# A change to a kernel

A Trainium2 kernel in Tile for eight cores. Each change is traced through the code before it is run; then its result is given, and at the end why.

## The inputs

From the reference program:

~~~python
D_MODEL = 1024
BATCH = 1
SEQ = 1024
DEPTH = 1
CHUNK = 64
BLOCK_Q = 128
SB_HEADS = 8
SB_HEAD_DIM = 64
SB_WIDTH = SB_HEADS * SB_HEAD_DIM
DIFF_HEADS = 4
DIFF_HEAD_DIM = 64
DIFF_WIDTH = DIFF_HEADS * 2 * DIFF_HEAD_DIM
REL_BUCKETS = 32
REL_MAX_DIST = 128
D_FF = 4 * D_MODEL
N_BRANCHES = 2
IN_COLS = 3 * SB_WIDTH + 3 * DIFF_WIDTH + N_BRANCHES * D_MODEL
NORM_EPS = 1e-6
kernel_name = "hybrid_stickbreak_diffattn_block"
_drawn_inputs = setup_float32
def setup_float32(seed: int = 0) -> dict:
    key = jax.random.key(0)
    ks = jax.random.split(key, 20)
    f32 = jnp.float32
    def w(k, shape, fan_in):
        return jax.random.normal(k, shape, f32) * (fan_in ** -0.5)
    def gain(k, shape):
        return 1.0 + 0.02 * jax.random.normal(k, shape, f32)
    return {
        "x": jax.random.normal(ks[0], (BATCH, SEQ, D_MODEL), f32),
        "w_in": w(ks[1], (DEPTH, D_MODEL, IN_COLS), D_MODEL),
        "w_sb_out": w(ks[2], (DEPTH, SB_WIDTH, D_MODEL), SB_WIDTH),
        "w_diff_out": w(ks[3], (DEPTH, DIFF_WIDTH, D_MODEL), DIFF_WIDTH),
        "w_o": w(ks[4], (DEPTH, D_MODEL, D_MODEL), D_MODEL),
        "lambda_q1": 0.1 * jax.random.normal(ks[5], (DEPTH, DIFF_HEAD_DIM), f32),
        "lambda_k1": 0.1 * jax.random.normal(ks[6], (DEPTH, DIFF_HEAD_DIM), f32),
        "lambda_q2": 0.1 * jax.random.normal(ks[7], (DEPTH, DIFF_HEAD_DIM), f32),
        "lambda_k2": 0.1 * jax.random.normal(ks[8], (DEPTH, DIFF_HEAD_DIM), f32),
        "w_subln": gain(ks[9], (DEPTH, 2 * DIFF_HEAD_DIM)),
        "rel_bias": 0.5 * jax.random.normal(ks[10], (REL_BUCKETS, DIFF_HEADS), f32),
        "g_pre_mix": gain(ks[11], (DEPTH, D_MODEL)),
        "g_post_mix": gain(ks[12], (DEPTH, D_MODEL)),
        "g_pre_mlp": gain(ks[13], (DEPTH, D_MODEL)),
        "g_post_mlp": gain(ks[14], (DEPTH, D_MODEL)),
        "w_up": w(ks[15], (DEPTH, D_MODEL, D_FF), D_MODEL),
        "w_down": w(ks[16], (DEPTH, D_FF, D_MODEL), D_FF),
    }
def setup_float32(seed=0):
    import zlib
    import numpy as np
    out = dict(_drawn_inputs(seed))
    spreads = {}
    factors = {'lambda_q1': 64.0,
     'w_subln': 4.401,
     'g_post_mix': 10.551,
     'g_pre_mlp': 12.679,
     'g_post_mlp': 18.233}
    for name, (base, spread) in spreads.items():
        noise = np.random.default_rng([zlib.crc32(name.encode()), seed]).standard_normal(out[name].shape)
        drawn = base * np.exp(spread * noise) if base else spread * noise
        out[name] = __import__('jax').numpy.asarray(drawn.astype(out[name].dtype))
    for name, factor in factors.items():
        out[name] = (out[name] * factor).astype(out[name].dtype)
    return out
def setup_inputs():
    return {k: jnp.asarray(v).astype(jnp.bfloat16) for k, v in setup_float32(0).items()}
~~~

## The kernel

This version passes the check below. Parts that the changes do not touch are left out, as marked.

~~~python
import contextlib
import concourse.bass as bass
import concourse.tile as tile
from concourse import mybir
from concourse.libnrt import PhysicalAddress
from concourse.replica_groups import get_dma_mask_from_physical, logical_to_physical_core_id
F32 = mybir.dt.float32
BF = mybir.dt.bfloat16
AF = mybir.ActivationFunctionType
OP = mybir.AluOpType
AX = mybir.AxisListType
POOL = mybir.EngineType.Pool
ALL = [list(range(8))]
EPS = 1e-6
STARTS = [0, 1, 2, 3, 4, 5, 6, 7, 8, 12, 16, 23, 32, 46, 64, 91]
def input_shard_spec():
    return {
        "x": (None, ("core_a", "core_b", "hbm"), None),
        "rel_bias": (None, ("core_a", "core_b")),
        "w_up": (None, None, "hbm"),
        "w_down": (None, "hbm", None),
    }
def route(arm, rank):
# ... lines 24 to 26 left out
    return dict(pid=pa.pnc, routing_id=pa.rid, dma_engine_mask=mask), bin(mask).count("1")
def kernel(tc, ins, outs):
    nc = tc.nc
    out = outs[0]
    x = ins["x"]
    w_in = ins["w_in"]
# ... lines 33 to 35 left out
    with st:
        cst = st.enter_context(tc.sbuf_pool(name="cst", bufs=1))
        sm = st.enter_context(tc.sbuf_pool(name="sm", bufs=2))
        early = contextlib.ExitStack()
        wk = early.enter_context(tc.sbuf_pool(name="wk", bufs=2))
        ps = st.enter_context(tc.psum_pool(name="ps", bufs=1))
        dram = st.enter_context(tc.tile_pool(name="dram", bufs=1, space=bass.MemoryType.DRAM))
        def bank(shape, dt, name):
            return ps.tile(shape, dt, name=name, tag="bank", bufs=7)
# ... lines 45 to 51 left out
        dve.memset(epsc[:], EPS)
        xown = cst.tile([128, 1024], BF, name="xown")
        nc.sync.dma_start(out=xown[:], in_=x[0, :, :])
        gcol = cst.tile([17, 128], BF, name="gcol")
        nc.sync.dma_start(out=gcol[0:8, :], in_=ins["g_pre_mix"][0, :].rearrange("(k p) -> k p", p=128))
        nc.sync.dma_start(out=gcol[8:16, :], in_=ins["g_pre_mlp"][0, :].rearrange("(k p) -> k p", p=128))
        nc.sync.dma_start(out=gcol[16:17, :], in_=ins["w_subln"][0:1, :])
        pid = nc.partition_id()
        wA = cst.tile([128, 8, 128], BF, name="wA")
        wB = cst.tile([128, 8, 128], BF, name="wB")
        wV = cst.tile([128, 8, 128], BF, name="wV")
        def wcols(off, n):
# ... lines 64 to 73 stand in the diff
        wo = cst.tile([128, 8, 1024], BF, name="wo")
        wup = cst.tile([128, 8, 2048], BF, name="wup")
        gpostB = cst.tile([128, 1024], BF, name="gpostB")
        gpmB = cst.tile([128, 1024], BF, name="gpmB")
        lams = []
        for n in ("lambda_q1", "lambda_k1", "lambda_q2", "lambda_k2"):
            lt = cst.tile([128, 64], BF, name="l_" + n)
            lams.append((lt, ins[n][0:1, :].to_broadcast([128, 64])))
        queue = []
        paced = []
        def sync_dep(a, b):
            tc.add_manual_dep(a.ins, b.ins.name, mybir.DependencyInfo(mybir.DependencyClass.Sync, mybir.DependencyReason.DATA), reason="pace")
        def pload(dst, src, first=None):
            d = nc.sync.dma_start(out=dst, in_=src)
            if first is not None:
                sync_dep(d, first)
            if paced:
                tc.add_manual_dep(d.ins, paced[-1].ins.name, mybir.DependencyInfo(mybir.DependencyClass.NoSync, mybir.DependencyReason.DATA), reason="order")
            if len(paced) >= 3:
                sync_dep(d, paced[-3])
            paced.append(d)
            return d
# ... lines 96 to 114 stand in the diff
        nones = cst.tile([128, 128], BF, name="nones")
        pool.memset(nones[:], -1.0)
# ... lines 117 to 123 stand in the diff
            wb = bank([128, 512], F32, "wb")
            for _ in range(n):
                pe.matmul(wb[:], lhsT=zb[:, 0:128], rhs=zb[:], start=True, stop=True)
        qTs = cst.tile([128, 1024], BF, name="qTs")
        qTd = cst.tile([128, 1024], BF, name="qTd")
        dve.memset(qTs[64:128, :], 0.0)
        dve.memset(qTd[0:64, :], 0.0)
        kT = cst.tile([128, 1024], BF, name="kT")
        V = cst.tile([128, 3, 8, 64], BF, name="V")
        lcum = cst.tile([128, 1024], BF, name="lcum")
        dve.memset(lcum[:], 0.0)
        yps = ps.tile([128, 8, 64], F32, name="yps", tag="acc", bufs=1)
        def rms_rstd(ss, scale, name, bias=None, w=1):
            r = sm.tile([128, w], F32, name=name)
            act.activation(r[:], ss, AF.Ln, scale=scale, bias=epsc[:] if bias is None else bias)
            act.activation(r[:], r[:], AF.Exp, scale=-0.5)
# ... lines 140 to 145 left out
        warm(5)
        junk = wk.tile([128, 1024], BF, name="P", bufs=3)
        act.activation(junk[:], xown[:], AF.Square, accum_out=ss[:])
        r = rms_rstd(ss[:], 1.0 / 1024, "rstd")
        pt = [bank([128, n, 128], BF, "pt") for n in (4, 4)]
        gps = bank([128, 32], BF, "gps")
        for k in range(8):
            pe.transpose(pt[k // 4][:, k % 4, :], xown[:, 128 * k:128 * k + 128], ident[:])
            if k == 2:
                pe.transpose(gps[:, 0:17], gcol[:], ident[0:17, 0:17])
        gT = cst.tile([128, 17], BF, name="gT")
        dve.tensor_copy(gT[:], gps[:, 0:17])
        gTf = cst.tile([128, 16], F32, name="gTf")
# ... lines 159 to 185 stand in the diff
            dve.tensor_copy(tabf[:], tab0[:])
            dve.tensor_scalar(tab[:], tabf[:], tabf[0:1, 15:16], None, OP.subtract)
            gvec = cst.tile([1, 384], BF, name="gvec")
            dve.memset(gvec[:], 0.0)
            for b in range(16):
                lo = STARTS[b]
                hi = STARTS[b + 1] - 1 if b < 15 else 255
                if b < 15:
                    dve.tensor_copy(gvec[0:1, 255 - hi:255 - lo + 1], tab[0:1, b:b + 1].to_broadcast([1, hi - lo + 1]))
# ... lines 195 to 200 stand in the diff
            gap = gd[:]
            nc.gpsimd.dma_start(out=brev[:], in_=bass.AP(gap.tensor, gap.offset, [[1, 128], [1, 256]]))
            pool.memset(brev[64:128, 192:256], -1.0e30)
# ... lines 204 to 210 stand in the diff
        PRI = {
            ('qk', 0): -0.28, ('v', 0): -0.12, ('g', 0): 1.15, ('qk', 1): -0.37, ('v', 1): -0.31, ('g', 1): 0.75,
            ('qk', 2): -0.69, ('v', 2): -0.04, ('g', 2): 1.19, ('qk', 3): -0.59, ('v', 3): 0.46, ('g', 3): 1.6,
            ('df', 0): 0.56, ('sb', 0, 0): 0.53, ('sb', 0, 1): 0.52, ('df', 1): 0.43, ('sb', 1, 0): 0.5, ('sb', 1, 1): 0.49,
            ('df', 2): 0.54, ('sb', 2, 0): 0.47, ('sb', 2, 1): 0.49, ('df', 3): 0.54, ('sb', 3, 0): -0.31, ('sb', 3, 1): 0.24,
            ('df', 4): 0.75, ('sb', 4, 0): 14.78, ('sb', 4, 1): -0.13, ('df', 5): 0.44, ('sb', 5, 0): 13.36, ('sb', 5, 1): -0.39,
            ('df', 6): 0.26, ('sb', 6, 0): 8.72, ('sb', 6, 1): -0.35, ('df', 7): 0.13, ('sb', 7, 0): 10.8, ('sb', 7, 1): -0.32,
            'lam': 1.22, 'so': 1.29, 'vx': 0.72, 'm': 12.58, 'lc': 0.43, ('dd', 7): 0,
            ('dd', 4): 0, ('pt', 3): 1, ('lcp', 3, 0): 1, 'rl': 0.7, ('dd', 0): 1, ('lcp', 3, 1): 1,
            ('dd', 1): 1, ('dd', 2): 1, ('pt', 0): 0, ('pt', 2): 1, ('pt', 1): 0, ('lcp', 2, 1): 0,
            ('dd', 3): 0, ('lcp', 5, 1): 0, ('pt', 4): 0, ('lcp', 1, 0): 1, ('lcp', 2, 0): 0, ('dd', 6): 0,
# ... lines 222 to 226 left out
        done = {}
        units = []
        last = {}
        def op(eng, cost, need=(), alloc=None, free=None, sets=(), lat=0.25):
            return dict(eng=eng, cost=cost, need=need, alloc=alloc or {}, free=free or {}, sets=sets, lat=lat)
        def add(name, gen, t=0.0):
            units.append([PRI.get(name, 0.0), gen, next(gen), t])
        def run_units():
            while units:
                best = None
                for u in units:
                    o = u[2]
                    if any(k not in done for k in o["need"]) or any(len(slots[r]) < n for r, n in o["alloc"].items()):
                        continue
                    t = max([u[3], FREE.get(o["eng"], 0.0)] + [done[k] for k in o["need"]])
                    for r, n in o["alloc"].items():
# ... lines 243 to 249 left out
                for r, n in o["alloc"].items():
# ... lines 251 to 256 left out
                for k in o["sets"]:
                    done[k] = end + o["lat"]
                try:
                    u[2] = next(u[1])
                    u[3] = end + (0.12 if u[2]["eng"] == o["eng"] else o["lat"])
                except StopIteration:
                    units.remove(u)
        PC = 0.0005
        def AC(n):
            return 0.07 + 0.00083 * n
        def DC(n):
# ... lines 268 to 281 stand in the diff
            def v2(tile_, lo):
                return tile_[lo:lo + 64, c0:c0 + 256].rearrange("p (t c) -> p t c", t=2)
            yield op("dve", DC(256), sets=[("q", 2 * p), ("q", 2 * p + 1)])
            dve.scalar_tensor_tensor(v2(qTs, 0), pq[0:64], 0.125, rs[0:64], OP.mult, OP.mult)
            yield op("dve", DC(256), sets=[("k", 2 * p), ("k", 2 * p + 1)])
            dve.tensor_tensor(kT[:, c0:c0 + 256].rearrange("p (t c) -> p t c", t=2), pk, rs, OP.mult)
# ... lines 288 to 312 stand in the diff
            if PRI.get(("lcp", j, c), 0) > 0:
                yield op("pool", 0.15 + 0.0019 * n, need=need, sets=[("lc", j, c)])
                pool.tensor_tensor(lcum[:, lo:hi], lcum[:, lo:hi], L[:, :n], OP.add)
            else:
                yield op("dve", 0.07 + 0.00055 * n, need=need, sets=[("lc", j, c)])
                dve.tensor_tensor(lcum[:, lo:hi], lcum[:, lo:hi], L[:, :n], OP.add)
        def u_stick(j, c):
            lo, hi = max(128 * j, 512 * c), 512 * c + 512
            n = hi - lo
            qn = [("q", t) for t in range(lo // 128, hi // 128)]
            diag = lo == 128 * j
            yield op("pe", (n + 128 * diag) * PC, need=[("k", j)] + qn, alloc={"bank": 1, "sb": 1})
            z = bank([128, 512], F32, "z")
            pe.matmul(z[:, :n], lhsT=kT[:, 128 * j:128 * j + 128], rhs=qTs[:, lo:hi], start=True, stop=True)
            if diag:
                pe.matmul(z[:, 0:128], lhsT=ident[:], rhs=nmask[:], start=False, stop=True, skip_group_check=True)
            yield op("act", AC(n))
            e = wk.tile([128, 512], F32, name="e", bufs=6)
            act.activation(e[:, :n], z[:, :n], AF.Exp)
            yield op("act", AC(n), sets=[("ln", j, c)])
            last["ln"] = act.activation(e[:, :n], e[:, :n], AF.Ln, bias=1.0)
            yield op("dve", DC(n))
            L = wk.tile([128, 512], BF, name="L", bufs=6)
            dve.scalar_tensor_tensor(L[:, :n], z[:, :n], 20.0, e[:, :n], OP.max, OP.min)
            yield op("pe", n * PC)
            pe.matmul(z[:, :n], lhsT=ntri[:], rhs=L[:, :n], start=False, stop=True, skip_group_check=True)
            if j < 4 * c + 3:
                yield op("pe", n * PC, need=[("lc", j + 1, c)], sets=[("o1", j, c)])
                pe.matmul(z[:, :n], lhsT=nones[:], rhs=lcum[:, lo:hi], start=False, stop=True, skip_group_check=True)
            else:
                done[("o1", j, c)] = 0.0
            if j > 0:
                add("lc", u_lcum(j, c, L, lo, hi), FREE["pe"])
            yield op("act", AC(n), free={"bank": 1})
            w = wk.tile([128, 512], BF, name="w", bufs=6)
            act.activation(w[:, :n], z[:, :n], AF.Exp)
            first = (j, c) == (7, 1)
            yield op("pe", n // 128 * 64 * PC, need=[("v", j)] + ([] if first else [("pv", 7, 1)]), sets=[("pv", j, c)], free={"sb": 1})
            for a in range(n // 128):
                t = lo // 128 + a
                pe.matmul(yps[:, t, :], lhsT=w[:, 128 * a:128 * a + 128], rhs=V[:, 0, j, :], start=first, stop=(j == 0), skip_group_check=True)
        dsend = cst.tile([128, 8, 128], BF, name="dsend")
        def u_diff(t):
# ... lines 356 to 359 left out
            for i, (a, b) in enumerate(cks):
                yield op("pe", (b - a + 128) * PC, need=[("qd", t), ("bias",)] + [("k", j) for j in range(a // 128, b // 128)] + ([("s", t + 1)] if t < 7 else []), alloc={"bank": 1, "df": 1} if i == 0 else {"bank": 1}, sets=[("s", t)] if i == nc_ - 1 else [])
                s_ = bank([128, 512], F32, "s_")
                ss_.append(s_)
                pe.matmul(s_[:, :b - a], lhsT=qTd[:, 128 * t:128 * t + 128], rhs=kT[:, a:b], start=True, stop=True)
                for o in range(2):
                    kt = t - 1 + o
                    if a <= 128 * kt < b:
                        pe.matmul(s_[:, 128 * kt - a:128 * kt - a + 128], lhsT=jrev[:], rhs=brev[:, 128 * o:128 * o + 128], start=False, stop=True, skip_group_check=True)
            nm = sm.tile([128, 2], F32, name="nm", bufs=4)
            for i, (a, b) in enumerate(cks):
# ... lines 371 to 375 left out
            P = wk.tile([128, 1024], BF, name="P", bufs=3)
            l = sm.tile([128, 2], F32, name="l", bufs=4)
            rl = sm.tile([128, 1], F32, name="rl", bufs=4)
            for i, (a, b) in enumerate(cks):
                yield op("act", AC(b - a) + 0.1, free={"bank": 1})
                act.activation(P[:, a:b], ss_[i][:, :b - a], AF.Exp, bias=nm[:, 0:1], accum_out=l[:, i:i + 1])
            add("rl", u_recip(t, l, rl, nc_), FREE["act"] + 0.2)
            yield op("pe", nk * PC, alloc={"bank": 1})
# ... lines 384 to 387 left out
            PT = wk.tile([128, 8, 128], BF, name="PT", bufs=3)
            if PRI.get(("pt", t), 0) > 0:
                yield op("act", AC(nk), free={"bank": 1})
                act.activation(PT[:, 0:t + 1, :], tp[:, 0:t + 1, :], AF.Copy)
# ... lines 392 to 394 left out
            yield op("pe", nk * PC, need=[("vd",)], alloc={"bank": 1})
# ... lines 396 to 398 left out
            if PRI.get(("dd", t), 0) > 0:
                yield op("act", 0.2, need=[("rl", t)], free={"bank": 1, "df": 1}, sets=[("d", t)])
                act.activation(dsend[:, t, :], o_[:], AF.Copy, scale=rl[:])
            else:
                yield op("dve", 0.22, need=[("rl", t)], free={"bank": 1, "df": 1}, sets=[("d", t)])
                dve.tensor_scalar(dsend[:, t, :], o_[:], rl[:], None, OP.mult)
        def u_recip(t, l, rl, nc_):
            yield op("dve", 0.14 if nc_ == 2 else 0.07, sets=[("rl", t)])
            if nc_ == 2:
                dve.tensor_tensor(l[:, 0:1], l[:, 0:1], l[:, 1:2], OP.add)
            dve.reciprocal(rl[:], l[:, 0:1])
# ... lines 410 to 416 stand in the diff
                for k in range(8):
                    pe.matmul(pg[:, m, :], lhsT=wG[:, k, c:c + 128], rhs=hown[:, k, :], start=(k == 0), stop=(k == 7))
            eg = wk.tile([128, 512], F32, name="e", bufs=6)[:].rearrange("p (m c) -> p m c", m=4)
            yield op("act", AC(512), free={"bank": 1})
            act.activation(eg, pg[:], AF.Exp, scale=-1.0)
            yield op("act", AC(512))
            act.activation(eg, eg, AF.Ln, bias=1.0)
            yield op("act", AC(512), sets=[("g", g)])
            act.activation(sg[:, 4 * g:4 * g + 4, :], eg, AF.Exp, scale=-1.0)
        ysend = cst.tile([128, 8, 64], BF, name="ysend")
# ... lines 427 to 440 stand in the diff
            for a in range(4):
                tpyi = pe.transpose(tpy[:, a, :], yr[:, a, :], ident[:])
            arrived(tpyi)
            yield op("dve", 0.34, free={"bank": 1})
            dve.tensor_copy(yT[:], tpy[:])
            for hh in range(2):
                yield op("pe", 2048 * PC, need=[("g", hh)], alloc={"bank": 1})
                psb = bank([128, 4, 128], F32, "psb")
                for nt in range(4):
                    for k in range(4):
                        c = 128 * (4 * hh + nt)
                        pe.matmul(psb[:, nt, :], lhsT=wsb[:, k, c:c + 128], rhs=yT[:, k, :], start=(k == 0), stop=(k == 3))
                yield op("dve", DC(512), free={"bank": 1}, sets=[("t1", hh)])
                sl = slice(4 * hh, 4 * hh + 4)
# ... lines 455 to 468 stand in the diff
                yield op("dve", 0.42, need=[("lam",)])
                ydi = dve.scalar_tensor_tensor(yd[:, :, 64 * o:64 * o + 64], dr[:, :, 1, 64 - 64 * o:128 - 64 * o], neglam[:], dr[:, :, 0, 64 * o:64 * o + 64], OP.mult, OP.add)
            arrived(ydi)
            ydq = wk.tile([128, 512], F32, name="e", bufs=6)[:].rearrange("p (h c) -> p h c", h=4)
            dss = wk.tile([128, 4], F32, name="dss", bufs=1)
            yield op("dve", 0.7, sets=[("dss",)])
            dve.tensor_tensor(ydq[:, 2:4, :], yd[:, 2:4, :], yd[:, 2:4, :], OP.mult)
            dve.tensor_reduce(dss[:, 2:4], ydq[:, 2:4, :], AX.X, OP.add)
            yield op("act", 0.9)
            for h in range(2):
                act.activation(ydq[:, h, :], yd[:, h, :], AF.Square, accum_out=dss[:, h:h + 1])
            drs = rms_rstd(dss[:], 1.0 / 128, "drs", w=4)
            ydn = wk.tile([128, 4, 128], BF, name="ydn", bufs=1)
            yield op("dve", 0.48, sets=[("ydn",)])
            dve.tensor_tensor(ydn[:, 1:4, :], yd[:, 1:4, :], drs[:, 1:4].unsqueeze(2).to_broadcast([128, 3, 128]), OP.mult)
            yield op("act", 0.2)
            act.activation(ydn[:, 0, :], yd[:, 0, :], AF.Copy, scale=drs[:, 0:1])
            ydT = wk.tile([128, 4, 128], BF, name="ydT", bufs=1)
            tpd = []
            for h in range(2):
                yield op("pe", 0.13, alloc={"bank": 1})
                tpd.append(bank([128, 2, 128], BF, "tpd"))
# ... lines 491 to 493 left out
            act.activation(ydT[:, 0:2, :], tpd[0][:], AF.Copy, scale=subw[:])
            yield op("dve", 0.3, free={"bank": 1})
            dve.tensor_scalar(ydT[:, 2:4, :], tpd[1][:], subw[:], None, OP.mult)
            for q_ in range(4):
                yield op("pe", 1024 * PC, alloc={"bank": 1})
                pdf = bank([128, 2, 128], F32, "pdf")
                for nn in range(2):
                    nt = 2 * q_ + nn
                    for k in range(4):
                        pe.matmul(pdf[:, nn, :], lhsT=wdf[:, k, 128 * nt:128 * nt + 128], rhs=ydT[:, k, :], start=(k == 0), stop=(k == 3))
                add("m", u_merge(q_, pdf), FREE["pe"] + 0.2)
        def u_merge(q_, pdf):
            sl = slice(2 * q_, 2 * q_ + 2)
            yield op("dve", 0.34, need=[("g", 2 + q_ // 2)], free={"bank": 1})
            dve.tensor_tensor(mT[:, sl, :], sg[:, 8 + 2 * q_:10 + 2 * q_, :], pdf[:], OP.mult)
            yield op("dve", 0.21, need=[("t1", q_ // 2)])
            dve.tensor_tensor(mT[:, sl, :], mT[:, sl, :], t1[:, sl, :], OP.add)
        def u_lam():
            lsum = wk.tile([128, 2], F32, name="lsum", bufs=1)
            lj = wk.tile([128, 64], F32, name="lj", bufs=1)
            for i in range(2):
                yield op("dve", 0.3, need=[("lamw",)])
                dve.tensor_tensor(lj[:], lams[2 * i][0][:], lams[2 * i + 1][0][:], OP.mult)
                dve.tensor_reduce(lsum[:, i:i + 1], lj[:], AX.X, OP.add)
            lexp = wk.tile([128, 2], F32, name="lexp", bufs=1)
            yield op("act", 0.1)
            act.activation(lexp[:], lsum[:], AF.Exp)
            yield op("dve", 0.2, sets=[("lam",)])
            dve.tensor_tensor(neglam[:], lexp[:, 1:2], lexp[:, 0:1], OP.subtract)
            dve.tensor_scalar(neglam[:], neglam[:], 0.2, None, OP.subtract)
        wdn = cst.tile([128, 16, 1024], BF, name="wdn", tag="wG")
        held = []
        def arrived(inst):
            held.append(inst)
# ... lines 528 to 537 stand in the diff
        def u_load():
# ... lines 539 to 549 stand in the diff
            add(("qk", p), u_qk(p))
            add(("v", p), u_v(p))
        for j, c in sticks:
            add(("sb", j, c), u_stick(j, c))
        for i, t in enumerate(range(7, -1, -1)):
# ... lines 555 to 561 stand in the diff
        run_units()
        early.close()
        late = st.enter_context(tc.sbuf_pool(name="late", bufs=1, reuse_waits="tile"))
        pieces = ((0, 512), (512, 768), (768, 1024))
        po = [bank([128, b - a], F32, "po") for a, b in pieces]
        for i, ks in ((0, range(4)), (1, range(4)), (2, range(4)), (0, range(4, 8)), (1, range(4, 8)), (2, range(4, 8))):
            a, b = pieces[i]
            for k in ks:
                pe.matmul(po[i][:], lhsT=mT[:, k, :], rhs=wo[:, k, a:b], start=(k == 0), stop=(k == 7))
        ss1 = late.tile([128, 3], F32, name="ss1")
        junk1 = late.tile([128, 1024], BF, name="junk1")
        pg1 = late.tile([128, 1024], BF, name="pg1")
        b1 = late.tile([128, 1], F32, name="b1")
        for i, (a, b) in enumerate(pieces):
            act.activation(junk1[:, a:b], po[i][:], AF.Square, accum_out=ss1[:, i:i + 1])
        def gpost(i):
            a, b = pieces[i]
            dve.tensor_tensor(pg1[:, a:b], po[i][:], gpostB[:, a:b], OP.mult)
        gpost(0)
        dve.tensor_tensor(b1[:], ss1[:, 0:1], ss1[:, 1:2], OP.add)
        dve.tensor_scalar(b1[:], b1[:], 1.0 / 1024, EPS, OP.mult, OP.add)
        gpost(1)
        gpost(2)
        r1 = rms_rstd(ss1[:, 2:3], 1.0 / 1024, "r1", bias=b1[:])
        dr1 = late.tile([128, 128], BF, name="dr1")
        dve.tensor_scalar(dr1[:], ident[:], r1[:], None, OP.mult)
# ... lines 588 to 590 left out
        for (a, b), tp_ in zip(cuts, tpx):
            for k in range(a, b):
                pe.matmul(tp_[:, k - a, :], lhsT=xown[:, 128 * k:128 * k + 128], rhs=ident[:], start=(k == a), stop=False, skip_group_check=True)
# ... lines 594 to 596 left out
        for (a, b), tp_ in zip(cuts, tpx):
            for k in range(a, b):
                pe.matmul(tp_[:, k - a, :], lhsT=pg1[:, 128 * k:128 * k + 128], rhs=dr1[:], start=False, stop=True, skip_group_check=True)
            if a == 0:
                for k in range(a, b):
                    act.activation(x2T[:, k, :], tp_[:, k - a, :], AF.Copy, scale=gTf[:, 8 + k:9 + k])
            else:
                dve.tensor_tensor(x2T[:, a:b, :], tp_[:], gT[:, 8 + a:8 + b].unsqueeze(2).to_broadcast([128, b - a, 128]), OP.mult)
        order.close()
        x2 = late.tile([128, 1024], BF, name="x2")
        for c in range(2):
            sl = slice(512 * c, 512 * c + 512)
            dve.scalar_tensor_tensor(x2[:, sl], pg1[:, sl], r1[:], xown[:, sl], OP.mult, OP.add)
        def collect(dst, src, n, stream):
            with tc.collective(replica_groups=ALL, shared_outs=[dst[:, 1:8]], sems=1, stream=stream) as cc:
                (sem,) = cc.sems
                for arm in tc.SwitchCoreId([POOL], n=128):
                    r = int(arm.logical) % 8
                    if r:
                        to, _ = route(arm, 0)
                        cc.remote_dma(dst[:, r], src, remote_sem=sem, **to)
                    else:
                        cc.wait_entry_barrier(synchronizes=[dst[:, 1:8]])
                        cc.wait_inc(sem, arrivals(arm, 1, 8), acquire=[dst[:, 1:8]])
        def arrivals(arm, lo, hi):
            me = arm.pa.phys
            return sum(bin(get_dma_mask_from_physical(logical_to_physical_core_id(int(arm.logical) + q), me)).count("1") for q in range(lo, hi))
        W = 512
        xall = cst.tile([128, 8, W], BF, name="xall", tag="wsb")
        mall = cst.tile([128, 8, W], BF, name="mall", tag="wdf")
        xpT = late.tile([128, 8, 128], BF, name="xpT")
        with tc.collective(replica_groups=ALL, shared_outs=[xpT[:]], sems=1, stream="x") as cc:
            (sem,) = cc.sems
            for arm in tc.SwitchCoreId([POOL], n=128):
                to, n = route(arm, (int(arm.logical) % 8) ^ 1)
                cc.remote_dma(xpT[:], x2T[:], remote_sem=sem, **to)
            cc.wait_inc(sem, 16, acquire=[xpT[:]])
# ... lines 634 to 638 left out
        dve.tensor_tensor(r2s[:], r2[:], r2[:], OP.mult)
        r24 = late.tile([128, 1], F32, name="r24")
        dve.tensor_scalar(r24[:], r2s[:], r2s[:], 1.0 / 1024, OP.mult, OP.mult)
        uT = late.tile([128, 2, 16, 128], BF, name="uT")
        def up(slot, src):
            for g in range(4):
                pu = bank([128, 4, 128], F32, "pu")
                for m in range(4):
                    c = 128 * (4 * g + m)
                    for k in range(8):
                        pe.matmul(pu[:, m, :], lhsT=wup[:, k, c:c + 128], rhs=src[:, k, :], start=(k == 0), stop=(k == 7))
                rl_ = late.tile([128, 4, 128], BF, name="rl_", bufs=2)
                act.activation(rl_[:], pu[:], AF.Relu)
                dve.tensor_tensor(uT[:, slot, 4 * g:4 * g + 4, :], rl_[:], rl_[:], OP.mult)
# ... lines 653 to 662 left out
        for c in range(2):
            sl = slice(512 * c, 512 * c + 512)
            act.activation(part[:, sl], pdp[c][:], AF.Copy)
        prv = late.tile([128, 1024], BF, name="prv")
        with tc.collective(replica_groups=ALL, shared_outs=[prv[:]], sems=1, stream="p") as cc:
            (sem,) = cc.sems
            for arm in tc.SwitchCoreId([POOL], n=128):
                to, n = route(arm, (int(arm.logical) % 8) ^ 1)
                cc.remote_dma(prv[:], part[:], remote_sem=sem, **to)
            cc.wait_inc(sem, 16, acquire=[prv[:]])
# ... lines 673 to 676 left out
        for i, (a, b) in enumerate(((0, 512), (512, 896), (896, 1024))):
# ... lines 678 to 682 left out
                    pe.matmul(pdo[:, :n], lhsT=ident[:], rhs=prv[:, a:b], start=False, stop=False)
            act.activation(junk1[:, a:b], pdo[:, :n], AF.Square, accum_out=ss3[:, i:i + 1])
            dve.scalar_tensor_tensor(mgA[:] if i == 0 else mgB[:, a - W:b - W], pdo[:, :n], r2s[:], gpmB[:, a:b], OP.mult, OP.mult)
            if i == 0:
                collect(mall, mgA[:], 8, "m")
            if i == 1:
                dve.tensor_tensor(b3[:], ss3[:, 0:1], ss3[:, 1:2], OP.add)
                dve.tensor_scalar(b3[:], b3[:], r24[:], EPS, OP.mult, OP.add)
        r3 = rms_rstd(ss3[:, 2:3], r24[:], "r3", bias=b3[:])
        fcuts = ((512, 768), (768, 1024))
        groups = (((1, 4), (4, 8)), ((1, 8),))
        fin = late.tile([128, 1024], BF, name="fin")
# ... lines 695 to 703 stand in the diff
                r = int(arm.logical) % 8
                if r:
                    to, _ = route(arm, 0)
# ... lines 707 to 713 stand in the diff
                    for i, (c, lo, hi) in enumerate(parts):
                        cc.wait_inc(sems[i], arrivals(arm, lo, hi), acquire=[bufs[i]])
        with tc.If(pid == 0):
            def rows(lo, hi, a, b):
                return out[0, 128 * lo:128 * hi, a:b].rearrange("(r p) f -> p r f", p=128)
            def store(eng, buf, lo, hi, a, b):
                if hi - lo > 1:
                    eng.dma_start(out=rows(lo, hi, a, b), in_=buf)
                else:
                    eng.dma_start(out=out[0, 128 * lo:128 * hi, a:b], in_=buf)
            def finish(eng, r):
                eng.scalar_tensor_tensor(mall[:, r], mall[:, r], r3all[:, r], xall[:, r], OP.mult, OP.add)
            def store_b(eng, i):
                c, lo, hi = parts[i]
                store(eng, bufs[i], lo, hi, *fcuts[c])
            sp, aq = nc.sync, nc.scalar
            with tc.manual_schedule(engines={mybir.EngineType.SP, ACTe, DVEe}):
                store(sp, fin[:, 512:768], 0, 1, 512, 768)
                store(aq, fin[:, 768:1024], 0, 1, 768, 1024)
                dve.scalar_tensor_tensor(fin[:, 0:W], mgA[:], r3[:], x2[:, 0:W], OP.mult, OP.add)
                for r in (1, 2):
                    finish(dve, r)
                for r in (5, 6, 7):
                    act.activation(mall[:, r], mall[:, r], AF.Copy, scale=r3all[:, r])
# ... lines 738 to 740 left out
                store(sp, fin[:, 0:W], 0, 1, 0, W)
# ... lines 742 to 750 left out
~~~

## The check

Each version is built for the chip and then run in the instruction-level simulator with its race detector on. The run must end, and the outputs must be finite and agree with the reference within bounds. A version can fail by a data race, a semaphore race, a deadlock, NaN or inf, wrong values, a read of memory that it has not written, or a refusal by the build. The simulator fills memory that was never written with NaN and refuses most reads of bytes that still belong to an earlier tile. Tile gives a tile its slot at its first write; tiles of one tag take their slots in the order in which the code first writes them, while other ready work may be reordered; a deadlock over slots is found when the kernel is built.

## Change 1, to the kernel above

~~~diff
--- before.py
+++ after.py
@@ -64,10 +64,8 @@
             return w_in[0, :, bass.ds(off, n)].rearrange("(k p) n -> p k n", p=128)
         nc.sync.dma_start(out=wA[:, :, 0:64], in_=wcols(pid * 64, 64))
         nc.sync.dma_start(out=wA[:, :, 64:128], in_=wcols(pid * 64 + 1536, 64))
-        nc.sync.dma_start(out=wB[:, :, 0:64], in_=wcols(pid * 64 + 512, 64))
-        nc.sync.dma_start(out=wB[:, :, 64:128], in_=wcols(pid * 64 + 2048, 64))
         tab0 = cst.tile([1, 32], BF, name="tab0")
-        nc.sync.dma_start(out=tab0[:], in_=ins["rel_bias"][:, 0:1].rearrange("b o -> o b"))
+        nc.gpsimd.dma_start(out=tab0[:], in_=ins["rel_bias"][:, 0:1].rearrange("b o -> o b"))
         wsb = cst.tile([128, 4, 1024], BF, name="wsb", tag="wsb")
         wG = cst.tile([128, 8, 2048], BF, name="wG", tag="wG")
         wdf = cst.tile([128, 4, 1024], BF, name="wdf", tag="wdf")
@@ -96,19 +94,18 @@
         def load_rest(first):
             pload(wV[:, :, 0:64], wcols(pid * 64 + 1024, 64), first)
             pload(wV[:, :, 64:128], wcols(pid * 64 + 2560, 64))
-            for k in range(8):
-                pload(wG[:, k, :], w_in[0, 128 * k:128 * k + 128, 3072:5120])
-            for k in range(2):
-                pload(wsb[:, 2 * k:2 * k + 2, :], ins["w_sb_out"][0, 256 * k:256 * k + 256, :].rearrange("(k p) n -> p k n", p=128))
+            for g in range(4):
+                for k in range(4):
+                    pload(wG[:, 2 * k:2 * k + 2, 512 * g:512 * g + 512], w_in[0, 256 * k:256 * k + 256, 3072 + 512 * g:3584 + 512 * g].rearrange("(k p) n -> p k n", p=128))
+            for k in range(4):
+                pload(wsb[:, k, :], ins["w_sb_out"][0, 128 * k:128 * k + 128, :])
             for lt, src in lams:
                 pload(lt[:], src)
-            for k in range(2):
-                pload(wdf[:, 2 * k:2 * k + 2, :], ins["w_diff_out"][0, 256 * k:256 * k + 256, :].rearrange("(k p) n -> p k n", p=128))
             for k in range(4):
-                pload(wo[:, 2 * k:2 * k + 2, :], ins["w_o"][0, 256 * k:256 * k + 256, :].rearrange("(k p) n -> p k n", p=128))
+                pload(wdf[:, k, :], ins["w_diff_out"][0, 128 * k:128 * k + 128, :])
+            for k in range(8):
+                pload(wo[:, k, :], ins["w_o"][0, 128 * k:128 * k + 128, :])
             pload(gpostB[:], ins["g_post_mix"][0:1, :].to_broadcast([128, 1024]))
-            for k in range(2):
-                pload(wup[:, k, :], ins["w_up"][0, 128 * k:128 * k + 128, :])
         ntri = cst.tile([128, 128], BF, name="ntri")
         pool.memset(ntri[:], -1.0)
         pool.affine_select(ntri[:], ntri[:], pattern=[[-1, 128]], compare_op=OP.is_ge, fill=0.0, base=0, channel_multiplier=1)
@@ -117,7 +114,7 @@
         nmask = cst.tile([128, 128], BF, name="nmask")
         pool.memset(nmask[:], 0.0)
         pool.affine_select(nmask[:], nmask[:], pattern=[[1, 128]], compare_op=OP.is_gt, fill=-1.0e30, base=0, channel_multiplier=-1)
-        hTs = [cst.tile([128, 8, 4, 128], BF, name="hT%d" % i, tag="hT%d" % i) for i in range(2)]
+        hTs = [cst.tile([128, 8, 2, 128], BF, name="hT%d" % i, tag="hT%d" % i) for i in range(4)]
         zb = cst.tile([128, 512], BF, name="zb")
         dve.memset(zb[:], 0.0)
         def warm(n):
@@ -159,27 +156,34 @@
         dve.tensor_copy(gTf[:], gps[:, 0:16])
         subw = cst.tile([128, 1], F32, name="subw")
         xg = cst.tile([128, 8, 128], BF, name="xg")
-        dve.tensor_tensor(xg[:, 0:4, :], pt[0][:], gT[:, 0:4].unsqueeze(2).to_broadcast([128, 4, 128]), OP.mult)
+        for i in range(2):
+            dve.tensor_tensor(xg[:, 2 * i:2 * i + 2, :], pt[0][:, 2 * i:2 * i + 2, :], gT[:, 2 * i:2 * i + 2].unsqueeze(2).to_broadcast([128, 2, 128]), OP.mult)
         for k in range(4, 8):
-            act.activation(xg[:, k, :], pt[1][:, k - 4, :], AF.Copy, scale=gTf[:, k:k + 1])
+            xgi = act.activation(xg[:, k, :], pt[1][:, k - 4, :], AF.Copy, scale=gTf[:, k:k + 1])
+            if k == 4:
+                for o in range(2):
+                    d = nc.sync.dma_start(out=wB[:, :, 64 * o:64 * o + 64], in_=wcols(pid * 64 + 512 + 1536 * o, 64))
+                    sync_dep(d, xgi)
         rall = cst.tile([128, 8, 132], F32, name="rall")
         pay = cst.tile([128, 132], F32, name="pay")
         dve.memset(pay[:, 128:132], 0.0)
         hown = cst.tile([128, 8, 128], BF, name="hown")
-        with tc.collective(replica_groups=ALL, shared_outs=[hTs[0][:], hTs[1][:], rall[:]], sems=3, stream="h") as cc:
+        with tc.collective(replica_groups=ALL, shared_outs=[h[:] for h in hTs] + [rall[:]], sems=5, stream="h") as cc:
             incs = []
-            for i in range(2):
-                incs.append(cc.remote_dma_broadcast_einops(hTs[i][:].rearrange("p r k c -> p r (k c)"), xg[:, 4 * i:4 * i + 4, :].rearrange("p k c -> p (k c)"), remote_sem=cc.sems[i], repeat="R p f -> S p R f"))
-            sem2 = cc.sems[2]
+            def send(i):
+                incs.append(cc.remote_dma_broadcast_einops(hTs[i][:].rearrange("p r k c -> p r (k c)"), xg[:, 2 * i:2 * i + 2, :].rearrange("p k c -> p (k c)"), remote_sem=cc.sems[i], repeat="R p f -> S p R f"))
+            for i in range(3):
+                send(i)
+            sem2 = cc.sems[4]
             dg = cst.tile([128, 128], F32, name="dg")
             dve.tensor_scalar(dg[:], identf[:], r[:], None, OP.mult)
             prs = bank([128, 128], F32, "prs")
             pe.matmul(prs[:], lhsT=onesf[:], rhs=dg[:], start=True, stop=True)
-            warm(14)
+            warm(9)
             dve.tensor_copy(pay[:, 0:128], prs[:])
             dve.tensor_copy(pay[:, 128:129], r[:])
             inc2 = cc.remote_dma_broadcast_einops(rall[:], pay[:], remote_sem=sem2, repeat="R p f -> S p R f")
-            dve.tensor_tensor(hown[:], xg[:], pay[:, 0:128].unsqueeze(1).to_broadcast([128, 8, 128]), OP.mult)
+            send(3)
             dve.tensor_scalar(subw[:], gT[:, 16:17], 0.8, None, OP.mult)
             tab = cst.tile([1, 32], F32, name="tab")
             tabf = cst.tile([1, 32], F32, name="tabf")
@@ -195,6 +199,7 @@
                 lo2, hi2 = max(lo, 1), min(hi, 63)
                 if hi2 >= lo2:
                     dve.tensor_copy(gvec[0:1, 255 + lo2:255 + hi2 + 1], tab[0:1, 16 + b:17 + b].to_broadcast([1, hi2 - lo2 + 1]))
+            dve.tensor_tensor(hown[:], xg[:], pay[:, 0:128].unsqueeze(1).to_broadcast([128, 8, 128]), OP.mult)
             gd = dram.tile([1, 384], BF, name="gd")
             nc.gpsimd.dma_start(out=gd[:], in_=gvec[:])
             brev = cst.tile([128, 256], BF, name="brev")
@@ -204,7 +209,7 @@
             jrev = cst.tile([128, 128], BF, name="jrev")
             pool.memset(jrev[:], 1.0)
             pool.affine_select(jrev[:], jrev[:], pattern=[[1, 128]], compare_op=OP.is_equal, fill=0.0, base=-127, channel_multiplier=1)
-            for i in range(2):
+            for i in range(4):
                 cc.wait_inc(cc.sems[i], incs[i], acquire=[hTs[i][:]])
             cc.wait_inc(sem2, inc2, acquire=[rall[:]])
         last = {}
@@ -268,14 +273,13 @@
             return 0.08 + 0.00104 * n
         def u_qk(p):
             c0 = 256 * p
-            for i in range(4):
-                half = i // 2
-                yield op("pe", 1024 * PC, alloc={"bank": 1} if i == 0 else None, need=[("h", half)])
+            for i in range(8):
+                qr, wt, cc0 = i // 2, (wA, wB)[i % 2], 256 * (i % 2)
+                yield op("pe", 512 * PC, alloc={"bank": 1} if i == 0 else None, need=[("h", qr)] + ([("wB",)] if i == 1 else []))
                 if i == 0:
                     pab = bank([128, 512], F32, "pab")
-                wt, cc0 = (wB, 256) if i % 2 else (wA, 0)
-                for k in range(4):
-                    last.setdefault("pe", pe.matmul(pab[:, cc0:cc0 + 256], lhsT=wt[:, 4 * half + k, :], rhs=hTs[half][:, 2 * p:2 * p + 2, k, :], start=(i == 0 and k == 0), stop=(half == 1 and k == 3), skip_group_check=True))
+                for k in range(2):
+                    last.setdefault("pe", pe.matmul(pab[:, cc0:cc0 + 256], lhsT=wt[:, 2 * qr + k, :], rhs=hTs[qr][:, 2 * p:2 * p + 2, k, :], start=(i == 0 and k == 0), stop=(qr == 3 and k == 1), skip_group_check=True))
             pq = pab[:, 0:256].rearrange("p (t c) -> p t c", t=2)
             pk = pab[:, 256:512].rearrange("p (t c) -> p t c", t=2)
             rs = rall[:, 2 * p:2 * p + 2, 0:128]
@@ -288,25 +292,26 @@
             yield op("dve", DC(256), sets=[("qd", 2 * p), ("qd", 2 * p + 1)], free={"bank": 1})
             dve.scalar_tensor_tensor(v2(qTd, 64), pq[64:128], 0.125, rs[64:128], OP.mult, OP.mult)
         def u_v(p):
-            for i in range(4):
-                half, u = i // 2, i % 2
-                yield op("pe", 512 * PC, alloc={"bank": 1} if i == 0 else None, need=[("wV",), ("h", half)])
+            for i in range(8):
+                qr, u = i // 2, i % 2
+                yield op("pe", 256 * PC, alloc={"bank": 1} if i == 0 else None, need=[("wV",), ("h", qr)])
                 if i == 0:
                     pv = bank([128, 2, 128], F32, "pv")
-                for k in range(4):
-                    pe.matmul(pv[:, u, :], lhsT=hTs[half][:, 2 * p + u, k, :], rhs=wV[:, 4 * half + k, :], start=(i == 0 and k == 0), stop=(half == 1 and k == 3), skip_group_check=True)
+                for k in range(2):
+                    pe.matmul(pv[:, u, :], lhsT=hTs[qr][:, 2 * p + u, k, :], rhs=wV[:, 2 * qr + k, :], start=(i == 0 and k == 0), stop=(qr == 3 and k == 1), skip_group_check=True)
             for u in range(2):
                 t = 2 * p + u
                 yield op("act", AC(128), sets=[("v", t)], free={"bank": 1} if u else None)
                 act.activation(V[:, 0:2, t, :], pv[:, u, :].rearrange("p (a d) -> p a d", a=2), AF.Copy, scale=rall[:, t, 128:129])
         def u_vx():
-            yield op("pool", 4.0, need=[("v", t) for t in range(8)], sets=[("vd",)])
+            yield op("none", 3.2, need=[("v", t) for t in range(8)], sets=[("vd",)])
             with tc.collective(replica_groups=ALL, shared_outs=[V[:, 2]], sems=1, stream="v") as cc:
                 (sem,) = cc.sems
                 for arm in tc.SwitchCoreId([POOL], n=128):
                     to, n = route(arm, (int(arm.logical) % 8) ^ 1)
                     cc.remote_dma(V[:, 2], V[:, 1], remote_sem=sem, **to)
                 cc.wait_inc(sem, 16, acquire=[V[:, 2]])
+            exchange()
         def u_lcum(j, c, L, lo, hi):
             n = hi - lo
             need = [("o1", j, c)] + ([("lc", j + 1, c)] if j < 4 * c + 3 else [])
@@ -410,7 +415,7 @@
         sg = cst.tile([128, 16, 128], BF, name="sg")
         def u_gate(g):
             for m in range(4):
-                yield op("pe", 1024 * PC, need=[("wG",)], alloc={"bank": 1} if m == 0 else None)
+                yield op("pe", 1024 * PC, need=[("wG", g)], alloc={"bank": 1} if m == 0 else None)
                 if m == 0:
                     pg = bank([128, 4, 128], F32, "pg")
                 c = 128 * (4 * g + m)
@@ -427,14 +432,26 @@
         yrecv = cst.tile([128, 8, 64], BF, name="yrecv")
         yT = cst.tile([128, 4, 128], BF, name="yT")
         t1 = cst.tile([128, 8, 128], BF, name="t1")
+        drecv = cst.tile([128, 8, 128], BF, name="drecv")
+        xch = {}
+        def exchange():
+            if not xch:
+                xch["cm"] = tc.collective(replica_groups=ALL, shared_outs=[yrecv[:], drecv[:]], sems=2, stream="a")
+                xch["cc"] = xch["cm"].__enter__()
+                xch["n"] = 0
+            return xch["cc"]
+        def exchanged():
+            xch["n"] += 1
+            if xch["n"] == 2:
+                xch["cm"].__exit__(None, None, None)
         def u_sbout():
             yield op("dve", DC(512), need=[("pv", 0, 0), ("pv", 0, 1)])
             dve.tensor_copy(ysend[:], yps[:])
-            with tc.collective(replica_groups=ALL, shared_outs=[yrecv[:]], sems=1, stream="a") as cc:
-                (sem,) = cc.sems
-                inc = cc.remote_dma_broadcast_einops(yrecv[:], ysend[:], remote_sem=sem, rearrange="R p S f -> S p R f")
-                cc.wait_inc(sem, inc, acquire=[yrecv[:]])
-            yield op("pool", 4.0)
+            cc = exchange()
+            inc = cc.remote_dma_broadcast_einops(yrecv[:], ysend[:], remote_sem=cc.sems[0], rearrange="R p S f -> S p R f")
+            cc.wait_inc(cc.sems[0], inc, acquire=[yrecv[:]])
+            exchanged()
+            yield op("none", 3.0)
             yield op("pe", 512 * PC, alloc={"bank": 1})
             tpy = bank([128, 4, 128], BF, "tpy")
             yr = yrecv[:].rearrange("p (a b) f -> p a (b f)", b=2)
@@ -455,14 +472,13 @@
                 dve.tensor_tensor(t1[:, sl, :], sg[:, sl, :], psb[:], OP.mult)
         neglam = cst.tile([128, 1], F32, name="neglam")
         mT = cst.tile([128, 8, 128], BF, name="mT")
-        drecv = cst.tile([128, 8, 128], BF, name="drecv")
         def u_dx():
             yield op("none", 0.0, need=[("d", t) for t in range(8)])
-            with tc.collective(replica_groups=ALL, shared_outs=[drecv[:]], sems=1, stream="a") as cc:
-                (sem,) = cc.sems
-                inc = cc.remote_dma_broadcast_einops(drecv[:], dsend[:], remote_sem=sem, rearrange="R p S f -> S p R f")
-                cc.wait_inc(sem, inc, acquire=[drecv[:]])
-            yield op("pool", 2.4)
+            cc = exchange()
+            inc = cc.remote_dma_broadcast_einops(drecv[:], dsend[:], remote_sem=cc.sems[1], rearrange="R p S f -> S p R f")
+            cc.wait_inc(cc.sems[1], inc, acquire=[drecv[:]])
+            exchanged()
+            yield op("none", 2.4)
             dr = drecv[:].rearrange("p (h b) f -> p h b f", b=2)
             yd = wk.tile([128, 512], F32, name="e", bufs=6)[:].rearrange("p (h c) -> p h c", h=4)
             for o in range(2):
@@ -528,10 +544,11 @@
             if len(held) == 2:
                 load_down()
         def load_down():
-            for k in range(2, 8):
-                d = pload(wup[:, k, :], ins["w_up"][0, 128 * k:128 * k + 128, :], held[0] if k == 2 else None)
-                if k == 2:
-                    sync_dep(d, held[1])
+            for g in range(4):
+                for k in range(2):
+                    d = pload(wup[:, 4 * k:4 * k + 4, 512 * g:512 * g + 512], ins["w_up"][0, 512 * k:512 * k + 512, 512 * g:512 * g + 512].rearrange("(k p) n -> p k n", p=128), held[0] if g + k == 0 else None)
+                    if g + k == 0:
+                        sync_dep(d, held[1])
             pload(gpmB[:], ins["g_post_mlp"][0:1, :].to_broadcast([128, 1024]))
             for k in range(8):
                 pload(wdn[:, 2 * k:2 * k + 2, :], ins["w_down"][0, 256 * k:256 * k + 256, :].rearrange("(k p) n -> p k n", p=128))
@@ -539,11 +556,13 @@
             yield op("none", 0.0, need=[("q", 7)])
             load_rest(last["pe"])
         sticks = [(7, 1), (6, 1), (5, 1), (4, 1), (3, 1), (3, 0), (2, 1), (2, 0), (1, 1), (1, 0), (0, 1), (0, 0)]
-        done[("h", 0)] = 0.0
-        done[("h", 1)] = 3.0
-        done[("bias",)] = 8.0
-        done[("wG",)] = 20.0
-        done[("wV",)] = 6.5
+        for i, t in enumerate((0.0, 2.9, 4.4, 7.3)):
+            done["h", i] = t
+        done[("wB",)] = 1.1
+        done[("bias",)] = 11.0
+        for g in range(4):
+            done["wG", g] = 14.0 + 4.0 * g
+        done[("wV",)] = 8.4
         add("vx", u_vx())
         add("ld", u_load())
         for i, p in enumerate((3, 2, 1, 0)):
@@ -555,7 +574,7 @@
             add(("df", t), u_diff(t))
         add("so", u_sbout())
         add("dx", u_dx())
-        done[("lamw",)] = 35.0
+        done[("lamw",)] = 35.5
         add("lam", u_lam())
         for g in range(4):
             add(("g", g), u_gate(g))
@@ -695,9 +714,9 @@
         for a, b in fcuts:
             dve.scalar_tensor_tensor(fin[:, a:b], mgB[:, a - W:b - W], r3[:], x2[:, a:b], OP.mult, OP.add)
         r3all = late.tile([128, 8, 1], F32, name="r3all")
-        fall = cst.tile([128, 2, 8, 256], BF, name="fall", tag="hT0")
+        fall = [cst.tile([128, 8, 256], BF, name="fall%d" % c, tag="hT%d" % c) for c in range(2)]
         parts = [(c, lo, hi) for c in range(2) for lo, hi in groups[c]]
-        bufs = [fall[:, c, lo:hi] for c, lo, hi in parts]
+        bufs = [fall[c][:, lo:hi] for c, lo, hi in parts]
         with tc.collective(replica_groups=ALL, shared_outs=bufs + [r3all[:, 1:8]], sems=len(parts) + 1, stream="g") as cc:
             sems = cc.sems
             for arm in tc.SwitchCoreId([POOL], n=128):
@@ -707,7 +726,7 @@
                     cc.remote_dma(r3all[:, r], r3[:], remote_sem=sems[-1], **to)
                     for i, (c, lo, hi) in enumerate(parts):
                         if lo <= r < hi:
-                            cc.remote_dma(fall[:, c, r], fin[:, fcuts[c][0]:fcuts[c][1]], remote_sem=sems[i], **to)
+                            cc.remote_dma(fall[c][:, r], fin[:, fcuts[c][0]:fcuts[c][1]], remote_sem=sems[i], **to)
                 else:
                     cc.wait_entry_barrier(synchronizes=bufs + [r3all[:, 1:8]])
                     cc.wait_inc(sems[-1], arrivals(arm, 1, 8), acquire=[r3all[:, 1:8]])
~~~

### Trace

1. Hunks in order.
 - Early loads: the `wB` loads leave this place, and `tab0` goes to `nc.gpsimd`.
 - `load_rest`: `wG` in 16 pieces; `wsb`, `wdf`, `wo` row block by row block; the first two `wup` loads go.
 - `hTs`: four tiles [128,8,2,128], tags hT0 to hT3.
 - `xg`: two DVE pieces, then ACT; `wB` loads tied to `xgi`.
 - "h" collective: five sems, four sends; `hown` moves later.
 - `u_qk`, `u_v`: eight PE steps each; needs `("h", qr)` and `("wB",)`.
 - `u_vx`: engine label "none", and it opens `exchange()`.
 - `u_gate`: need `("wG", g)`.
 - `u_sbout`, `u_dx`: one shared collective with two sems.
 - `load_down`: all of `wup` in eight pieces.
 - Planner times: h at 0.0, 2.9, 4.4, 7.3; wV 8.4; wB 1.1; bias 11.0; wG 14 + 4g; lamw 35.5.
 - `fall`: two tiles, tags hT0 and hT1.

2. `wB`. With o=0 the columns start at pid*64+512, with o=1 at pid*64+2048, the two deleted offsets. `sync_dep` is defined above, and `xgi` is bound at k == 4. `xgi` needs `xown` and `gcol`, whose loads do not depend on `wB`, so the wait closes no cycle. In the planner every i=1 step needs `("wB",)`, but the DMA is traced before `run_units`, so the write precedes the read in code.

3. `tab0` by the Pool queue: BF to BF, no cast and no transpose. The Trainium skill (DMA: Bandwidth & Descriptors) ties only transpose to the hardware queues, so this is legal.

4. Chunk indices in the load loops. `wG`: g=0,k=0 writes blocks 0:2, columns 0:512; g=2,k=1 writes 2:4, 1024:1536 from 4096:4608; g=3,k=3 writes 6:8, 1536:2048 from 4608:5120. All 8x2048 are covered. `wsb` and `wdf` run k=0..3, `wo` k=0..7. `wup`: k=0 gives blocks 0:4 from rows 0:512, k=1 blocks 4:8 from 512:1024, for four column groups. The two dropped `wup` rows are thus covered by `load_down`.

5. Does the split of h keep its operands? `send(i)` sends `xg[:, 2*i:2*i+2, :]` as 256 columns into `hTs[i]` viewed [128,8,256]. i=0,1 read DVE's pieces, i=2 and 3 ACT's blocks 4:6 and 6:8. `incs` fills in order 0,1,2,3, the last in `send(3)`, before `for i in range(4): cc.wait_inc(...)`. `sem2` is sems[4], disjoint from 0..3.

6. `u_qk` PSUM: i=0,k=0 starts and clears the bank's bits; i=1 writes columns 256:512 without start and overwrites where bits are clear, as the Trainium skill (PSUM) describes; i=2..7 add. Stop comes at qr=3,k=1 for both halves. lhsT block 2*qr+k runs 0,1 through 6,7 and matches the chunk that was sent. `u_v` follows the same pattern with u=0,1 in its two 128-column halves.

7. `hown` now follows the `gvec` copies but still precedes the gates in code; `pay[:, 0:128]` is written earlier and not changed again. Closed.

8. `wV`: who writes it before its first read? Its only printed loads are `pload(wV[:, :, 0:64], ...)` and `pload(wV[:, :, 64:128], ...)` in `load_rest`. That runs only when the planner takes `u_load`, `need=[("q", 7)]`. `u_v` does not need `ld`: its need is the constant `done[("wV",)] = 8.4` with `("h", qr)`. So code order depends on planner times, and the change moves both. This asks for a run of the planner.

9. Before the change, taking t + PRI as the rank (the ranking lines are left out) and queues free at 0. PE steps cost 0.512. qk2 and qk3 take h0 steps to 2.05, then qk1 and qk0 one step each to 3.07; h1 steps alternate qk2, qk3 and end at 5.12 for qk3. Its DVE step runs about 5.37 to 5.72, so `("q", 7)` becomes 5.97. `ld` ranks at 5.97 if its priority is the default 0.0; the first v unit, v1, at 6.5 - 0.31 = 6.19. `ld` comes first, consistent with a passing version.

10. After the change, PE steps cost 0.256. First trips: qk2, qk3, qk1 take i=0 to 0.768; qk2 i=1 waits for wB and runs 1.1 to 1.356. Middle: h1 work from 2.9, h2 work from 4.4, qk3 i=5 ending near 5.42, then the qk1 and qk0 backlog to about 7.2. Last quarter: qk2 i=6 runs 7.3-7.556, qk3 i=6 to 7.812, qk2 i=7 to 8.068, qk3 i=7 to 8.324.
 qk2's first DVE step starts at 8.318 and ends at 8.664. qk1 i=6 (rank 7.95) takes PE to 8.58. qk3's q step starts at 8.664 with rank 8.07, ends at 9.01, and sets `("q", 7)` to 9.26.

11. Candidates then: v1 at t = max(8.4, 8.58), rank 8.27; qk0 i=6 at 8.58 - 0.28 = 8.30; qk2's k step at 9.01 - 0.69 = 8.32; `ld` at 9.26. v1 is taken, since all its keys are in `done` and four of seven banks are held by qk units. Its `pe.matmul(... rhs=wV[:, 2 * qr + k, :] ...)` is traced about 1 µs of planner time before `ld`. On plain t the order is the same, 8.58 against 9.26.

12. Could a priority save it? `ld` would need about -1.0 or less. The shown `PRI` lists 'lam', 'so', 'vx', 'm' together without 'ld', and its lowest entry is -0.69; lines 222 to 226 and 243 to 249 are left out, so this is likely and not certain. The result of that order: a matmul reads `wV` with no earlier write, and the later DMA becomes a write after that read. No semaphore can then bring the data in time.

13. The shared "a" collective. `u_vx` opens it after its own "v" block closes. `u_dx` needs all `("d", t)`, which need `("vd",)`; `u_sbout` needs the last pv units, which need every v. Each uses its own sem, and `exchanged()` closes at 2, before the "x" collective. Pool's order is the same on every core, and each send precedes its own wait, so no cycle appears.

14. Gates and `fall`. Gate g reads columns 512g to 512g+511, the group loaded for g; Tile orders the actual read after the load, whose code position is in `load_rest`, with planner needs at 14.0 and later, after `ld`. `fall[c]` takes 8*256*2 = 4096 bytes, equal to an hT tile of 8*2*128*2; `bufs` keep shapes [128,3,256], [128,4,256], [128,7,256].

15. Weighing. Data, indices, sems and shapes of the regrouping agree. The weak place is the emission order of `u_v` against `u_load`: h3 at 7.3 pushes `("q", 7)` to about 9.26 while wV is declared ready at 8.4, so `wV` is expected to be read in code before `load_rest` writes it. The unseen planner lines leave a real chance of a pass; the forecast is a read of memory that was never written.

Verdict before the run: it reads memory that it has not written, or goes out of bounds (chance of passing: 36 in 100).

### Result

The version read memory that it had not written, or went out of bounds.

~~~text
concourse.bass_interp.WorkerFailure: Worker process crashed during simulation: 1 (exit code 1), 3 (exit code 1), 4 (exit code 1), 7 (exit code 1)
Worker 1 raised RuntimeError: Attempt to read data for sbuf tensor wV_132 (id: 14) accessed memory that's uninitialized
(The other workers' errors are in this exception's `raised`, and on stderr.)
~~~

## Trying a fix

Steps 8 to 12 found it: the uninitialized `wV_132` is the `wV` that `u_v` reads before `u_load` has traced `load_rest`. A constant in `done` does not by itself order them; a key `("ld",)` set by `u_load` can. The gates and `u_lam` rest on like constants.

~~~diff
--- before.py
+++ after.py
@@ -295,5 +295,5 @@
             for i in range(8):
                 qr, u = i // 2, i % 2
-                yield op("pe", 256 * PC, alloc={"bank": 1} if i == 0 else None, need=[("wV",), ("h", qr)])
+                yield op("pe", 256 * PC, alloc={"bank": 1} if i == 0 else None, need=[("ld",), ("wV",), ("h", qr)])
                 if i == 0:
                     pv = bank([128, 2, 128], F32, "pv")
@@ -416,5 +416,5 @@
         def u_gate(g):
             for m in range(4):
-                yield op("pe", 1024 * PC, need=[("wG", g)], alloc={"bank": 1} if m == 0 else None)
+                yield op("pe", 1024 * PC, need=[("ld",), ("wG", g)], alloc={"bank": 1} if m == 0 else None)
                 if m == 0:
                     pg = bank([128, 4, 128], F32, "pg")
@@ -529,5 +529,5 @@
             lj = wk.tile([128, 64], F32, name="lj", bufs=1)
             for i in range(2):
-                yield op("dve", 0.3, need=[("lamw",)])
+                yield op("dve", 0.3, need=[("ld",), ("lamw",)])
                 dve.tensor_tensor(lj[:], lams[2 * i][0][:], lams[2 * i + 1][0][:], OP.mult)
                 dve.tensor_reduce(lsum[:, i:i + 1], lj[:], AX.X, OP.add)
@@ -554,5 +554,5 @@
                 pload(wdn[:, 2 * k:2 * k + 2, :], ins["w_down"][0, 256 * k:256 * k + 256, :].rearrange("(k p) n -> p k n", p=128))
         def u_load():
-            yield op("none", 0.0, need=[("q", 7)])
+            yield op("none", 0.0, need=[("q", 7)], sets=[("ld",)], lat=0.0)
             load_rest(last["pe"])
         sticks = [(7, 1), (6, 1), (5, 1), (4, 1), (3, 1), (3, 0), (2, 1), (2, 0), (1, 1), (1, 0), (0, 1), (0, 0)]
~~~

`run_units` sets a step's keys and at once resumes its generator, so `load_rest` is traced before any unit that needs `("ld",)` is chosen. `u_load` needs only `("q", 7)`, which no v unit feeds, so no cycle arises. The v units move later in the plan, which may shift slots among units. The shared "a" collective has not yet been tested to its end, and a fault hidden there is the main risk. Chance of passing: 80 in 100.

The patched version passed the check.

The pass confirms that a `u_v` step traced before `load_rest` was the fault; the patched version was not run on a chip. It cures this with an order `u_v` needs. The constants 14.0 and up and 35.5 lie past the traced 9.26, so the gate and `u_lam` hunks are guards that no run tested alone. Given up: tracing `u_v` before `u_load`. The printed lines show no other place to mend.

## Why change 1 failed

Tile keeps dependences in code order, so a load emitted after a read is only a write after that read. The rule comes from the code and the message. A chip would be harmed (not run): `V` would be computed from whatever SBUF held.

The former kernel had no key that ordered the two; only its planner times (h at 3.0, `wV` at 6.5) and priorities put the load first.

The trace in hindsight. Step 8 asked the deciding question, and steps 10 and 11 carried it to the `wV` read.

Step 9 is false in "about 5.37 to 5.72": pair 2's k step (rank about 4.63) precedes pair 3's q step (4.78), which then runs about 5.67 to 6.02. So "becomes 5.97" should be about 6.27, and v1 no longer ranks "6.19" by then, since PE is busy to about 6.66: it ranks about 6.35. `ld` still comes first, by about 0.08.

Step 11's "about 1 µs" is the rank gap; the starts 8.58 and 9.26 differ by 0.68. Step 10's backlog "to about 7.2" stops at about 6.96, because pair 2's `i=6` (rank 6.61) precedes pair 0's `i=5` (6.80); step 11's "qk0 i=6" at 8.30 is therefore still `i=5`, and v1 is chosen all the same. Step 13's "which need every v" is not in the printed keys: `("pv", 0, c)` needs only `("v", 0)` and, through `("pv", 7, 1)`, `("v", 7)`.

Steps 9 to 12 rest on the left-out ranking lines and on a default priority for `ld`. The result settles step 12's doubt: no hidden priority saved the order. That pair 1's step was the first to read `wV` stays likely. The patched version leaves the planner times as the change set them and passes.

To carry over. When planner times are changed in a kernel whose emission order comes from a cost model, check each buffer whose load is emitted by a unit: every unit that reads it should need, directly or through other keys, a key set by the loading unit, or the planner's whole order must be shown to emit the load first. A load traced before `run_units`, such as that of `wB`, needs no such key. A planted ready time does not by itself order the two in code.
